# A change to a kernel

A Trainium2 kernel in raw Bass. Each change is traced through the code before it is run; then its result is given, and at the end why.

## The inputs

From the reference program:

~~~python
D_MODEL = 1024
BATCH = 1
SEQ = 256
DEPTH = 2
GRID_W = 64
CTX_LEN = 256
EPS = 1e-6
M_HEADS = 4
M_DH = D_MODEL // M_HEADS
M_WIDTH = M_HEADS * M_DH
M_CHUNK = 128
A_HEADS = 8
A_DH = D_MODEL // (2 * A_HEADS)
A_WIDTH = A_HEADS * 2 * A_DH
Q_BLOCK = 128
ROPE_BASE = 10000.0
H_WIDTH = D_MODEL
H_EMB = 33
H_FFN = 64
H_DECAY_MIN_PCT = 0.3
H_DECAY_MAX_PCT = 1.5
SHORT_CONV = 3
N_EXPERTS = 32
N_GROUPS = 4
TOPK_GROUPS = 1
TOP_K = 2
D_EXPERT = 512
MOE_BLOCK = 128
IN_SPLITS = (M_WIDTH, M_WIDTH, M_WIDTH, M_WIDTH, 4 * M_HEADS,
             A_WIDTH, A_WIDTH, A_WIDTH,
             H_WIDTH, H_WIDTH, H_WIDTH,
             3 * D_MODEL)
D_IN = sum(IN_SPLITS)
kernel_name = 'hybrid_mlstm_diffattn_hyena_moe_dit'
~~~

The reference program's inputs, by name, type and shape:

~~~text
x: float32 [1, 256, 1024]
c: float32 [1, 1024]
ctx: float32 [1, 256, 1024]
c_ctx: float32 [1024]
mod_w: float32 [2, 1024, 6144]
mod_b: float32 [2, 6144]
norm1_g: float32 [2, 1024]
norm2_g: float32 [2, 1024]
w_in: float32 [2, 1024, 13328]
merge_b: float32 [2, 3072]
m_conv_w: float32 [2, 3, 2048]
m_conv_b: float32 [2, 2048]
m_gate_b: float32 [2, 16]
m_norm_g: float32 [2, 256]
a_qnorm_g: float32 [2, 64]
a_knorm_g: float32 [2, 64]
a_lambda: float32 [2, 4, 64]
a_subln_g: float32 [2, 128]
h_conv_w: float32 [2, 3, 3072]
h_conv_b: float32 [2, 3072]
h_ffn_w1: float32 [2, 33, 64]
h_ffn_b1: float32 [2, 64]
h_ffn_w2: float32 [2, 64, 64]
h_ffn_b2: float32 [2, 64]
h_ffn_w3: float32 [2, 64, 2048]
h_freq: float32 [2, 64]
h_decay: float32 [2, 2048]
h_bias: float32 [2, 1024]
w_br_m: float32 [2, 1024, 1024]
w_br_a: float32 [2, 1024, 1024]
w_br_h: float32 [2, 1024, 1024]
w_out: float32 [2, 1024, 1024]
router_w: float32 [1024, 32]
router_b: float32 [32]
e_w1: float32 [2, 32, 1024, 512]
e_w3: float32 [2, 32, 1024, 512]
e_w2: float32 [2, 32, 512, 1024]
~~~

## The kernel

This version passes the check below. Parts that the changes do not touch are left out, as marked.

~~~python
import math
from contextlib import ExitStack, contextmanager
import numpy as np
import concourse.bass as bass
from concourse import mybir
P = 128
D = 1024
KC = D // P
SEQ = 256
NTOK = 2 * SEQ
DEPTH = 2
EPS = 1e-6
M_HEADS, M_DH = 4, 256
A_HEADS, A_DH = 8, 64
N_EXP, N_GRP, D_EXP, TOP_K = 32, 4, 512, 2
# ... lines 16 to 35 left out
N_COLS = 217
# ... lines 37 to 48 left out
class Early:
    def __init__(self, nc, n):
        self.sems = [nc.alloc_semaphore(f"early_in{i}") for i in range(n)]
# ... lines 52 to 57 left out
    def hand_over(self, sp, i, sem):
        sp.wait_ge(self.sems[i], self.counts[i])
        sp.sem_inc(sem, 16)
# ... lines 61 to 109 left out
def split_accumulate(pe, out, lhs, rhs, n, before=None):
# ... lines 111 to 124 left out
def gate_weights(K, branch, s):
    at = {2: (132, 140), 1: (164, 172), 0: (178, 186)}[branch][s]
    return halves(K, at, at + 4, KC * P, KC)
def value_weights(K, branch, s):
    at = {2: (148, 156), 1: (180, 188), 0: (170, 160)}[branch][s]
    return halves(K, at, at + 4, KC * P, KC)
def part_ahead(K, branch, part):
    s, at = ((0, slice(P, 2 * P)), (1, slice(P, 2 * P)), (0, slice(0, P)))[part]
# ... lines 133 to 135 left out
def round_ahead(act, K, branch, ahead, part):
    s, raw, (hi, lo) = part_ahead(K, branch, part)
    act.wait_ge(K.early.sems[s], K.early.counts[s])
    round_off(act, hi, raw).then_inc(ahead.rounded, 1)
def split_ahead(v, K, branch, ahead, part):
    s, raw, (hi, lo) = part_ahead(K, branch, part)
    v.wait_ge(ahead.rounded, part + 1)
    remainder(v, lo, raw, hi).then_inc(ahead.split, 1)
def gate_products(pe, K, l, branch, ahead, s, ks):
    t0, ns = spans(l)
    if 0 in ks:
        pe.wait_ge(ahead.split, s + 1)
# ... lines 148 to 153 left out
    if KC - 1 in ks:
        last.then_inc(ahead.done, 1)
# ... lines 156 to 203 left out
def stage_norm_filter(nc, K, l):
    first = l == 0
# ... lines 206 to 208 left out
    with stage(nc, *names) as (consts_in, late_consts_in, ones_set, tanh_done, silu_done, modulated, rows_copied, mod_turned, mod_step, layer_done, sin_in, sin_done,
# ... lines 210 to 212 left out
        zT, w1, w2, neg_t, _, _, delta, _ = (dst for dst, _ in filter_consts(K, l))
# ... lines 214 to 233 left out
        rows = K.f(166, 512)
        two_pi_lo = 2 * math.pi - two_pi_hi
        K.mix_ahead = following = Ahead(nc, f"hyena{l}")
# ... lines 237 to 239 left out
        def _(sp):
# ... lines 241 to 246 left out
            else:
                K.early.hand_over(sp, 3, consts_in)
                sp.sem_inc(late_consts_in, 16)
# ... lines 250 to 256 left out
        def _(pe):
# ... lines 258 to 265 left out
            def turn_modulation():
                pe.wait_ge(rows_copied, 1)
# ... lines 268 to 287 left out
            pe.matmul(K.ps[0:H_FFN, 0, 0:SEQ], w1, zT, start=True, stop=True).then_inc(layer_done, 1)
# ... lines 289 to 330 left out
        def _(v):
# ... lines 332 to 334 left out
            if first:
                v.memset(K.ones, 1.0).then_inc(ones_set, 1)
# ... lines 337 to 344 left out
                for n in range(DEPTH):
                    v.tensor_scalar(K.half_mb[:, n, :], K.cols[:, n, C_MB:C_MB + 24], 0.5, None, ALU.mult).then_inc(ones_set, 1)
# ... lines 347 to 393 left out
            if first:
# ... lines 395 to 401 left out
                for s in range(2):
                    v.scalar_tensor_tensor(out=K.gain[:, 0, 0, :, s], in0=K.mod[:, SC1:SC1 + KC, s], scalar=1.0,
                                           in1=K.cols[:, 0, C_N1:C_N1 + KC], op0=ALU.add, op1=ALU.mult).then_inc(mod_step, 1)
# ... lines 405 to 435 left out
        def _(act):
# ... lines 437 to 456 left out
            def keep(q):
                cs, ft, half = spectrum(q)
                act.wait_ge(spectra_done, q + 1)
                act.activation(K.spec[:, cs, ft, half * 512:half * 512 + 512], spectrum_bank(q), ACT.Copy).then_inc(copied, 1)
# ... lines 461 to 478 left out
            if first:
                act.wait_ge(modulated, FIRST_TILES)
                act.activation(rows, K.ps[:, 6, :], ACT.Copy).then_inc(rows_copied, 1)
# ... lines 482 to 495 left out
            def round_granule(j):
                K.early.wait(act, 0)
# ... lines 498 to 515 left out
def stage_hyena(nc, K, l):
    t0, ns = spans(l)
    nt = ns * SEQ
    names = ("tile_in0", "tile_in1", "tile_used", "projected", "centred", "convolved", "z_ready", "z_turned",
             "z_copied", "analysed", "mixed", "synthesised", "descaled", "unit_out", "chain", "w_rounded", "w_split")
    with stage(nc, *names) as (tile_in0, tile_in1, tile_used, projected, centred, convolved, z_ready, z_turned,
# ... lines 522 to 524 left out
        K.merge_ahead = ahead = Ahead(nc, f"merge{l}2")
# ... lines 526 to 547 left out
        def _(sp):
            def load(u, s):
                sp.dma_start(*hyena_tile(K, l, u, s)).then_inc(tile_in[s], 16)
            prefetch(sp, KC, load, lambda u: sp.wait_ge(w_split, u * 3 + 3), K.early, tile_in)
# ... lines 552 to 610 left out
        def _(act):
            act.sem_inc(descaled, 1)
            def weight(u, s, j, used=True):
# ... lines 614 to 617 left out
                elif s == 0 and j < 2:
                    act.sem_inc(w_rounded, 1)
# ... lines 620 to 624 left out
            def centre(u, s, j):
# ... lines 626 to 632 left out
                act.activation(out, projection(j, s), ACT.Identity, scale=K.cols[:, l, bass.ds(col, 1)],
                               bias=K.cols[:, l, bass.ds(u + (C_HCB + 8 * j), 1)]).then_inc(centred, 1)
            def copy_z(u):
                act.wait_ge(z_turned, u + 1)
                act.wait_ge(analysed, u)
                act.activation(ztok.rearrange("p t s c -> p s t c"),
                               turned.rearrange("p (s t c) -> p s t c", t=2, c=P), ACT.Copy).then_inc(z_copied, 1)
            def descale(u):
                act.wait_ge(synthesised, u + 1)
                act.wait_ge(unit_out, u + 2)
                act.activation(yc, back, ACT.Copy, scale=K.rn[:, bass.ds(u, 1)]).then_inc(descaled, 1)
# ... lines 644 to 668 left out
        def _(v):
            v.sem_inc(unit_out, 2)
# ... lines 671 to 673 left out
            for j in range(2):
                v.wait_ge(granules_ahead.split, j + 1)
                v.sem_inc(w_split, 1)
# ... lines 677 to 739 left out
def stage_merge(nc, K, l, branch, first):
    t0, ns = spans(l)
    nt = ns * SEQ
    order = {2: 0, 1: 1, 0: 2}[branch]
    with stage(nc, "tile_in0", "tile_in1", "cond_in", "cond_tanh", "cond_ready", "mod_in0", "mod_in1", "modulated", "mod_step", "first_rounded", "gate_split", "w_rounded", "w_split", "y_rounded", "y_split", "projected", "tanh_done", "gated",
# ... lines 745 to 749 left out
        ahead = K.merge_ahead
        K.mix_ahead = following = Ahead(nc, f"mix{l}{branch}")
# ... lines 752 to 761 left out
        bank = lambda s, j: gate_bank(branch, s) + j
# ... lines 763 to 798 left out
        def _(pe):
            pe.sem_inc(merged, 2)
# ... lines 801 to 812 left out
            pe.wait_ge(ahead.done, 2)
            pe.sem_inc(projected, 1)
# ... lines 815 to 834 left out
        def _(act):
# ... lines 836 to 863 left out
            K.early.wait(act, 0)
# ... lines 865 to 871 left out
            elif branch == 1:
                K.early.wait(act, 3)
# ... lines 874 to 881 left out
        def _(v):
# ... lines 883 to 888 left out
            if presplit:
                v.wait_ge(ahead.split, 3)
                v.sem_inc(w_split, 1)
# ... lines 892 to 903 left out
            def modulate(u, s):
# ... lines 905 to 907 left out
                for c in range(2):
                    for i, st in enumerate(streams):
                        products = w[:, c, :] if i else K.ps[:, 4 + 2 * c:6 + 2 * c, :].rearrange("p b n -> p (b n)")
                        v.scalar_tensor_tensor(out=products, in0=w[:, c, :], scalar=0.5, in1=cond[:, i, :], op0=ALU.mult, op1=ALU.mult,
                                               accum_out=K.mod[:, G1 + 2 * (mod_from + u) + c, st:st + 1]).then_inc(modulated, 1)
# ... lines 913 to 946 left out
            if (l, branch) in ((0, 0), (1, 1)):
                v.wait_ge(modulated, KC * 2 * ns)
                at = slice(G1, 48 + G1) if l == 0 else slice(48 + G1, 96)
                gains = ((0, 1, SC2, C_N2), (1, 0, SC1, C_N1)) if l == 0 else ((1, 1, SC2, C_N2),)
                for st in streams:
                    v.tensor_tensor(K.mod[:, at, st], K.mod[:, at, st], K.modb[:, at], ALU.add).then_inc(mod_step, 1)
                v.wait_ge(mod_step, ns)
                for gl, half, sc, g in gains:
                    for st in streams:
                        v.scalar_tensor_tensor(out=K.gain[:, gl, half, :, st], in0=K.mod[:, 48 * gl + sc:48 * gl + sc + KC, st], scalar=1.0,
                                               in1=K.cols[:, gl, g:g + KC], op0=ALU.add, op1=ALU.mult).then_inc(mod_step, 1)
# ... lines 958 to 961 left out
def stage_out(nc, K, l):
    t0, ns = spans(l)
    nt = ns * SEQ
    with stage(nc, "tile_in0", "tile_in1", "projected", "added", "squared", "summed", "w_rounded", "w_split", "y_rounded",
# ... lines 966 to 974 left out
        def _(sp):
            def load(u, s):
                sp.dma_start(*out_tile(K, l, u, s)).then_inc(tile_in[s], 16)
            prefetch(sp, KC // 2, load, lambda u: sp.wait_ge(w_split, u + 1), K.early, tile_in)
# ... lines 979 to 986 left out
        def _(pe):
            pe.sem_inc(added, 4 * ns)
# ... lines 989 to 1003 left out
        def _(act):
            def weights(u):
                s = u % 2
                act.wait_ge(tile_in[s], u // 2 * 16 + 16)
                if u == 0:
                    act.sem_inc(w_rounded, 1)
# ... lines 1010 to 1025 left out
        def _(v):
            def weights(u):
                v.wait_ge(w_rounded, u + 1)
                if u == 0:
                    v.wait_ge(tile_ahead.split, 1)
                    v.sem_inc(w_split, 1)
# ... lines 1032 to 1051 left out
def stage_attention(nc, K, l):
    t0, ns = spans(l)
    nt = ns * SEQ
# ... lines 1055 to 1061 left out
    with stage(nc, *names) as (consts_in, tile_in0, tile_in1, lam_step, lam_sum, q_projected, k_projected, v_projected,
# ... lines 1063 to 1067 left out
        K.merge_ahead = ahead = Ahead(nc, f"merge{l}1")
# ... lines 1069 to 1091 left out
        def _(sp):
# ... lines 1093 to 1095 left out
            prefetch(sp, KC, load, lambda u: sp.wait_ge(w_split, u * 3 + 3), K.early, tile_in)
# ... lines 1097 to 1102 left out
        def _(pe):
            def project_v(u, ks, wait=True):
# ... lines 1105 to 1164 left out
            def o_sums(u):
                pe.wait_ge(o_squared, u + 1)
                pe.wait_ge(roped, u * 2 + 2)
                pe.matmul(K.ps[:, 3, t0:], K.ones, osq[:, t0:], start=True, stop=True).then_inc(o_summed, 1)
# ... lines 1169 to 1194 left out
            pe.matmul(K.ps[:, 0, 0:2], K.ones[0:A_DH, :], prod, start=True, stop=True).then_inc(lam_sum, 1)
            pe.wait_ge(acts, 1)
            pe.wait_ge(values_ahead.done, 1)
            pe.sem_inc(v_projected, 1)
# ... lines 1199 to 1210 left out
        def _(act):
# ... lines 1212 to 1214 left out
            def weights(u, s, j, free):
# ... lines 1216 to 1219 left out
                if free is None and j < 2:
                    act.sem_inc(w_rounded, 1)
                else:
                    round_off(act, W[j][0], raw[s][:, j]).then_inc(w_rounded, 1)
            def copy_v(u):
                act.wait_ge(v_projected, u + 1)
                act.activation(vT, K.ps[:, 2, :], ACT.Copy).then_inc(vt_copied, 1)
            def values(u, s):
                act.wait_ge(v_turned, u + 1)
                act.activation(vt[s], K.ps[:, 2, :].rearrange("p (t d) -> p t d", d=P), ACT.Copy).then_inc(v_copied, 1)
# ... lines 1230 to 1240 left out
            def copy(u, n):
# ... lines 1242 to 1246 left out
                act.activation(wt[:, :, q0 % SEQ:q0 % SEQ + P],
                               K.ps[:, 6, 0:keys].rearrange("p (b q) -> p b q", q=P), ACT.Copy).then_inc(copied, 1)
# ... lines 1249 to 1305 left out
        def _(v):
            v.tensor_tensor(prod, K.lam4[:, l, 0:4:2], K.lam4[:, l, 1:4:2], ALU.mult).then_inc(lam_step, 1)
            v.tensor_scalar(gsub, K.cols[:, l, C_SUB:C_SUB + 1], 1.0 - lam_init, None, ALU.mult).then_inc(lam_step, 1)
            for j in range(2):
                v.wait_ge(values_ahead.split, j + 1)
                v.sem_inc(w_split, 1)
# ... lines 1312 to 1383 left out
def stage_mlstm(nc, K, l):
    t0, ns = spans(l)
    nt = ns * SEQ
# ... lines 1387 to 1392 left out
    with stage(nc, *names) as (raw_in0, raw_in1, w_rounded, w_split, qk_projected, centred, tapped, tanhed, qk_ready, v_projected,
# ... lines 1394 to 1404 left out
        first = [t0, t0, 0, 0]
# ... lines 1406 to 1410 left out
        K.merge_ahead = ahead = Ahead(nc, f"merge{l}0")
# ... lines 1412 to 1419 left out
        junk = K.f(126, 256)
# ... lines 1421 to 1449 left out
        def _(pe):
# ... lines 1451 to 1455 left out
            def gate_rows():
# ... lines 1457 to 1464 left out
                for r in range(8):
                    if r >= 3:
                        pe.wait_ge(copied, r - 2)
                    pe.matmul(K.ps[:, spread_bank(r), :], sel[:, r, :], M_all, start=True, stop=True).then_inc(spread, 1)
# ... lines 1469 to 1550 left out
        def _(act):
            def weights_after(h, i):
# ... lines 1553 to 1556 left out
                if g == 0:
                    act.wait_ge(gates_ahead.split, 2)
                    act.sem_inc(w_rounded, 1)
# ... lines 1560 to 1565 left out
            def prepare(h):
                def centre(j):
# ... lines 1568 to 1571 left out
                    act.activation(qk[j][:, j % 2, first[j]:], K.ps[:, j, first[j]:], ACT.Identity,
                                   scale=K.cols[:, l, bass.ds(col, 1)],
                                   bias=K.cols[:, l, bass.ds(h * 2 + (C_MCB + 8 * (j // 2) + j % 2), 1)]).then_inc(centred, 1)
# ... lines 1575 to 1588 left out
            def values(h):
# ... lines 1590 to 1592 left out
                for i in range(2):
                    act.activation(V[:, 2 * i:2 * i + 2, 0:256], K.ps[:, 4 + i, :].rearrange("p (t d) -> p t d", t=2),
                                   ACT.Copy).then_inc(v_copied, 1)
# ... lines 1596 to 1617 left out
            def spread_rows():
                for r in range(8):
                    act.wait_ge(spread, r + 1)
                    act.activation(K.neg_m[:, r, :], K.ps[:, spread_bank(r), :], ACT.Copy).then_inc(copied, 1)
            def root(h):
                act.preload_act_table_set(LN_EXP)
                for i, t in enumerate(tiles):
                    act.wait_ge(normed, h * NO + 2 * i + 2)
                    act.wait_ge(squared, h * NT + i)
                    act.activation(junk, K.hs[:, t, h, :], ACT.Square, accum_out=sums[:, h, i:i + 1]).then_inc(squared, 1)
# ... lines 1628 to 1659 left out
        def _(v):
            def weights_after(h, i):
# ... lines 1662 to 1664 left out
                if n == 0:
                    v.wait_ge(gates_ahead.split, 2)
                    v.sem_inc(w_split, 1)
# ... lines 1668 to 1670 left out
            def gate_scans():
                v.wait_ge(gates_ahead.done, 1)
                v.tensor_scalar(g, K.ps[:, GATE_BANK, :], K.cols[:, l, C_GB:C_GB + 1], None, ALU.add).then_inc(biased, 1)
# ... lines 1674 to 1734 left out
            def weights(h):
# ... lines 1736 to 1745 left out
                def bound(n):
# ... lines 1747 to 1753 left out
                    else:
                        v.sem_inc(bounded, 1)
# ... lines 1756 to 1769 left out
            def outputs(h):
                for n in range(0, NO, 4):
                    at = K.ps[:, 4:8, 256:257].rearrange("p (t d) a -> p t (d a)", d=2)
# ... lines 1773 to 1779 left out
                    v.tensor_tensor(dn, at, dn, ALU.max).then_inc(den_step, 1)
# ... lines 1781 to 1823 left out
def expert_tiles(K, l, e, s):
    up = lambda kib: K.f(kib, KC * D_EXP).rearrange("p (k f) -> p k f", k=KC)
    down = lambda kib: K.f(kib, 4 * D).rearrange("p (f d) -> p f d", f=4)
    places = (up(104 + 48 * s), up(120 + 48 * s), down(136 + 48 * s))
    return [(dst, K.A[w][l, bass.ds(e, 1)].rearrange("a p (k f) -> p (a k) f", k=k))
            for dst, w, k in zip(places, ("e_w1", "e_w3", "e_w2"), (KC, KC, 4))]
def stage_moe(nc, K, l):
    t0, ns = spans(l)
    nt = ns * SEQ
    T = nt // P
    A = TOP_K * nt
    SC = A // P
    S = SLOT // 2
# ... lines 1837 to 1849 stand in the diff
                               y_turned, combined, added, combine_step, chain):
        up_in = [[up_in0, up_in1], [up_in2, up_in3]]
        w2_in = [w2_in0, w2_in1]
        w1, w3, w2 = ([expert_tiles(K, l, 0, s)[i][0] for s in range(2)] for i in range(3))
        xg = [K.f(16 + 2 * s, KC * S).rearrange("p (k t) -> p k t", k=KC) for s in range(2)]
        th = [K.f(20 + s, HF) for s in range(2)]
        part, g = K.f(22, HF), K.f(23, HF)
        gT = [K.f(24 + s, HF).rearrange("p (j h t) -> p j h t", j=2, h=2) for s in range(2)]
        y = [K.f(26 + 2 * s, D // 2) for s in range(2)]
        xs = K.f(32 if l == 0 else 41, KC * (A + SLOT)).rearrange("p (k t) -> p k t", k=KC)
        ys = K.f(68, KC * (A + SLOT)).rearrange("p (k t) -> p k t", k=KC)
        dest = K.route[:, 0:2 * T].rearrange("p (t j) -> p t j", j=2)
# ... lines 1862 to 1873 stand in the diff
                                     start=(k == 0), stop=(k == KC - 1))
            return last
        def turn_gated(pe, s):
            for j in range(2):
                last = pe.transpose(K.ps[:, 4 * s, HF + j * P:HF + j * P + P], g[:, j * P:j * P + P], K.ident)
            return last
        def gated_turned(s):
            return K.ps[:, 4 * s, HF:2 * HF].rearrange("p (j h t) -> p j h t", j=2, h=2)
# ... lines 1882 to 1887 left out
        def turn_back(pe, s):
            for m in range(4):
                last = pe.transpose(K.ps[:, 4 * s + 3, m * P:m * P + P], y[s][:, m * P:m * P + P], K.ident)
# ... lines 1891 to 1894 left out
        with nc.Block() as block:
# ... lines 1896 to 1905 left out
            place = lambda n: (n % T, slice(n // T * 512, n // T * 512 + 512))
# ... lines 1907 to 1922 left out
            def _(sp):
                K.early.hand_over(sp, 3, consts_in)
                K.early.hand_over(sp, 0, up_in[0][0])
                sp.sem_inc(up_in[0][1], 16)
                K.early.hand_over(sp, 1, w2_in0)
                for i in range(3 - ns):
# ... lines 1929 to 1934 stand in the diff
                keep_busy(pe, K, 3, 7 if ns == 2 else 4)
                pe.wait_ge(consts_in, 16)
                for k in range(KC):
                    pe.wait_ge(normed, (k + 1) * ns)
# ... lines 1939 to 1946 left out
                def turn(n):
                    i, hf = n % T, n // T
                    for c in range(4):
                        k = 4 * hf + c
                        last = pe.transpose(turn_bank(n)[:, c * P:c * P + P], K.H[:, k, t0 + i * P:t0 + i * P + P], K.ident)
                    last.then_inc(h_turned, 1)
                for m, n in enumerate(early_turns):
# ... lines 1954 to 1956 left out
                    if ns == 2 and m == 0:
                        pe.wait_ge(logits_copied, 1)
                        pe.transpose(K.ps[:, 5, 0:P], logit_rows, K.ident).then_inc(logits_turned, 1)
# ... lines 1960 to 1966 left out
                def gather(n):
# ... lines 1968 to 1972 left out
                    if n >= 4:
                        pe.wait_ge(gathered, n - 3)
                    for q in range(2 * T):
                        if d == 0 and q % 2 == 0:
                            pe.wait_ge(onehot, c * T + q // 2 + 1)
                        last = pe.matmul(K.ps[:, 4 + n % 4, :], (h_hi, h_lo)[q % 2][:, q // 2, d * P:d * P + P],
                                         oh[:, q // 2, c * 512:c * 512 + 512], start=(q == 0), stop=(q == 2 * T - 1))
                    last.then_inc(sorted_, 1)
# ... lines 1981 to 1992 left out
            def _(act):
# ... lines 1994 to 2004 left out
                if ns == 2:
                    act.activation(logit_rows, K.ps[:, 4, 0:P], ACT.Copy).then_inc(logits_copied, 1)
# ... lines 2007 to 2010 left out
                for m, n in enumerate(turns):
                    act.wait_ge(h_turned, m + 1)
                    i, d = place(n)
                    act.activation(h_hi[:, i, d], turn_bank(n), ACT.Copy).then_inc(h_copied, 1)
                for n in range(KC * A // 512):
                    d, c = n % KC, n // KC
                    act.wait_ge(sorted_, n + 1)
                    act.activation(xs[:, d, c * 512:c * 512 + 512], K.ps[:, 4 + n % 4, :], ACT.Copy).then_inc(gathered, 1)
                act.wait_ge(gathered, KC * A // 512)
            @block.vector
            def _(v):
# ... lines 2022 to 2066 left out
                def rest(n):
                    v.wait_ge(h_copied, turns.index(n) + 1)
# ... lines 2069 to 2081 left out
                for c in range(A // 512):
                    at = slice(c * 512, c * 512 + 512)
                    for i in range(T):
                        do(v.tensor_scalar(oh[:, i, at], slot_iota[:, at], dest[:, i, 0:1], None, ALU.is_equal))
                        v.scalar_tensor_tensor(out=oh[:, i, at], in0=slot_iota[:, at], scalar=dest[:, i, 1:2], in1=oh[:, i, at].bitcast(F32),
                                               op0=ALU.is_equal, op1=ALU.add).then_inc(onehot, 1)
# ... lines 2088 to 2095 left out
                do(v.scalar_tensor_tensor(out=ovr, in0=ovr, scalar=float(S), in1=cum, op0=ALU.mult, op1=ALU.add))
                do(v.tensor_scalar(le, cumb, K.pidx, None, ALU.is_le))
                do(v.tensor_reduce(eb[:, 0:1], le, AX.X, ALU.add))
                do(v.tensor_scalar(eb[:, 0:1], eb[:, 0:1], float(N_EXP - 1), None, ALU.min))
                do(v.tensor_scalar(le, K.iota, eb[:, 0:1], None, ALU.is_equal))
                do(v.tensor_tensor(le, le, ovr, ALU.mult))
                do(v.tensor_reduce(eb[:, 1:2], le, AX.X, ALU.add))
                do(v.tensor_scalar(eb[:, 2:3], K.pidx, -float(S), -float(S + A), ALU.mult, ALU.add))
                do(v.tensor_tensor(eb[:, 1:2], eb[:, 1:2], eb[:, 2:3], ALU.add))
                do(v.tensor_tensor(eb[:, 3:4], cumb[:, N_EXP - 1:N_EXP], K.pidx, ALU.is_gt))
                do(v.tensor_tensor(eb[:, 1:2], eb[:, 1:2], eb[:, 3:4], ALU.mult))
                v.tensor_scalar(eb[:, 1:2], eb[:, 1:2], float(A), None, ALU.add).then_inc(starts_ready, 1)
                do(v.tensor_copy(ints[:, START:START + 32], start[0:1, :]))
                do(v.tensor_copy(ints[:, OVER_N:OVER_N + 1], cumb[0:1, N_EXP - 1:N_EXP]))
                v.wait_ge(starts_turned, 1)
                do(v.tensor_copy(ints[:, OVER_E:OVER_E + 16], K.ps[0:1, 0, P:P + 16]))
                do(v.tensor_copy(ints[:, OVER_S:OVER_S + 16], K.ps[0:1, 0, 2 * P:2 * P + 16]))
                v.wait_ge(onehot, T * A // 512)
        with nc.Block() as block:
            number = lambda eng: eng.value_load(ints[0:1, OVER_N:OVER_N + 1], min_val=0, max_val=n_over)
# ... lines 2116 to 2127 stand in the diff
                if ns == 2:
                    load_up(sp, 1, 1, 1)
                    load_down(sp, 1, 1)
                with sp.Fori(0, MID // 2 - 1) as i:
                    for s in range(2):
                        body(i * 2 + s, s)
                n = number(sp)
                for sem in (half_up, up, down_done):
                    sp.wait_ge(sem, MID - 1)
                for sem in (o_half, o_up, o_down):
                    sp.sem_inc(sem, 1)
                with sp.Fori(0, n_over) as b:
                    with sp.If(n > b):
                        e = sp.value_load(ints[0:1, bass.ds(b + OVER_E, 1)], min_val=0, max_val=N_EXP - 1)
                        for (dst, src), used, landed in zip(expert_tiles(K, l, e, 0), (o_half, o_up, o_down), (o_in1, o_in3, o_in2)):
# ... lines 2143 to 2149 stand in the diff
            @block.tensor
            def _(pe):
                pe.sem_inc(stored, 2)
                def back(e, s):
# ... lines 2154 to 2164 stand in the diff
                    turn_gated(pe, s).then_inc(g_turned, 1)
                    pe.wait_ge(g_copied, e + 1)
                    pe.wait_ge(w2_in[s], (e - s) * 8 + 16)
# ... lines 2168 to 2174 stand in the diff
                    back(at + MID - 1, 1)
                half_of_experts(0)
                n = number(pe)
                pe.wait_ge(stored, MID + 1)
                with pe.Fori(0, n_over) as b:
                    with pe.If(n > b):
                        pe.wait_ge(o_in1, b * 16 + 16)
                        pe.wait_ge(o_taken, b + 1)
                        raise_half(pe, 0, 0, range(KC)).then_inc(o_half, 1)
                        pe.wait_ge(o_in3, b * 16 + 16)
                        raise_half(pe, 0, 1, range(KC)).then_inc(o_up, 1)
# ... lines 2186 to 2194 left out
                half_of_experts(MID)
            @block.scalar
            def _(act):
                act.preload_act_table(ACT.Exp)
                def expert(e, s):
                    act.wait_ge(half_up, e + 1)
                    act.activation(th[s], K.ps[:, 4 * s, 0:HF], ACT.Tanh, scale=0.5).then_inc(tanh_done, 1)
                    act.wait_ge(g_turned, e + 1)
# ... lines 2203 to 2211 stand in the diff
                    with act.If(n > b):
                        act.wait_ge(o_half, b + 2)
                        act.wait_ge(o_step, b + 1)
                        act.activation(th[0], K.ps[:, 0, 0:HF], ACT.Tanh, scale=0.5).then_inc(o_tanh, 1)
                        act.wait_ge(o_turned, b + 1)
                        act.activation(gT[0], gated_turned(0), ACT.Copy).then_inc(o_copied, 1)
                        act.wait_ge(o_down, b + 2)
                        act.wait_ge(o_back, b + 1)
                        act.activation(y[0], K.ps[:, 2, :], ACT.Copy).then_inc(o_out, 1)
                act.wait_ge(o_back, n + 1)
                with act.Fori(0, MID // 2) as i:
                    for s in range(2):
                        expert(i * 2 + (MID + s), s)
            @block.vector
            def _(v):
# ... lines 2227 to 2234 left out
                def expert(e, s, first=False, then=True):
                    v.wait_ge(tanh_done, e + 1)
                    v.scalar_tensor_tensor(out=part, in0=th[s], scalar=1.0, in1=K.ps[:, 4 * s, 0:HF], op0=ALU.add,
                                           op1=ALU.mult).then_inc(gate_step, 1)
                    v.wait_ge(up, e + 1)
                    v.wait_ge(gate_step, e + 1)
                    v.scalar_tensor_tensor(out=g, in0=part, scalar=0.5, in1=K.ps[:, 4 * s + 1, 0:HF], op0=ALU.mult,
                                           op1=ALU.mult).then_inc(gated, 1)
                    if not first:
                        store(e - 1, 1 - s)
                    if then:
                        take(e + 2, s)
                    v.wait_ge(g_turned, e + 1)
                def half_of_experts(at, extra=None):
                    take(at, 0)
# ... lines 2250 to 2257 stand in the diff
                    expert(at + MID - 2, 0, then=False)
                    expert(at + MID - 1, 1, then=False)
                    store(at + MID - 1, 1)
                half_of_experts(0)
                v.wait_ge(stored, MID + 2)
                n = number(v)
                v.sem_inc(o_step, 1)
                v.sem_inc(o_stored, 1)
                v.sem_inc(o_back, 1)
                with v.Fori(0, n_over) as b:
                    with v.If(n > b):
# ... lines 2269 to 2272 left out
                        v.scalar_tensor_tensor(out=part, in0=th[0], scalar=1.0, in1=K.ps[:, 0, 0:HF], op0=ALU.add,
# ... lines 2274 to 2276 left out
                        v.scalar_tensor_tensor(out=g, in0=part, scalar=0.5, in1=K.ps[:, 1, 0:HF], op0=ALU.mult,
                                               op1=ALU.mult).then_inc(o_gated, 1)
                        v.wait_ge(o_back, b + 2)
                        v.wait_ge(o_stored, b + 1)
                        keep(v, 0, r).then_inc(o_stored, 1)
                half_of_experts(MID, n)
# ... lines 2283 to 2293 stand in the diff
                if l + 1 < DEPTH:
                    for dst, src in filter_consts(K, l + 1):
# ... lines 2296 to 2323 stand in the diff
                        v.scalar_tensor_tensor(out=y_lo[:, c, at], in0=K.ps[:, n % 2, :], scalar=w_slot[:, c:c + 1], in1=y_hi[:, c, at].bitcast(F32),
                                               op0=ALU.mult, op1=ALU.subtract).then_inc(y_split, 1)
                for d in range(KC):
                    v.wait_ge(combined, d + 1)
                    for q in range(2 - ns, 2):
                        v.scalar_tensor_tensor(out=K.X[:, d, q * SEQ:q * SEQ + SEQ], in0=K.ps[:, 2 + d % banks, q * SEQ - t0:q * SEQ - t0 + SEQ],
                                               scalar=K.mod[:, 48 * l + G2 + d, q:q + 1], in1=K.X[:, d, q * SEQ:q * SEQ + SEQ],
                                               op0=ALU.mult, op1=ALU.add).then_inc(added, 1)
# ... lines 2332 to 2340 stand in the diff
                        if n >= 2:
                            pe.wait_ge(y_split, n - 1)
                        for k in range(4):
                            last = pe.transpose(K.ps[:, n % 2, k * P:k * P + P], ys[:, 4 * hf + k, c * P:c * P + P], K.ident)
                        last.then_inc(y_turned, 1)
                def products(c, d):
                    out = K.ps[:, 2 + d % banks, 0:nt]
                    for n, y in enumerate((y_hi, y_lo)):
                        last = pe.matmul(out, y[:, c, d * P:d * P + P], pt[:, c, :], start=(c == n == 0), stop=(c == SC - 1 and n == 1))
                    if c == SC - 1:
                        last.then_inc(combined, 1)
                turn(0)
                pe.wait_ge(rows_copied, 4)
                for c in range(SC):
                    if c + 1 < SC:
                        turn(c + 1)
                    pe.wait_ge(pt_ready, c + 1)
                    pe.wait_ge(y_split, 2 * c + 2)
                    for d in range(banks):
                        products(c, d)
                for d in range(banks, KC):
                    pe.wait_ge(added, (d - banks + 1) * ns)
                    for c in range(SC):
# ... lines 2364 to 2372 stand in the diff
                    act.activation(y_hi[:, n // 2, n % 2 * 512:n % 2 * 512 + 512], K.ps[:, n % 2, :], ACT.Copy,
                                   scale=w_slot[:, n // 2:n // 2 + 1]).then_inc(y_rounded, 1)
def stage_result(nc, K):
    with stage(nc, "result_out") as (result_out,), nc.Block() as block:
# ... lines 2377 to 2381 left out
def build(nc, A):
    K = Core(A)
    LEFT.clear()
    with ExitStack() as ctx:
        sb = lambda n, s, d=F32: ctx.enter_context(nc.sbuf_tensor(n, s, d))
# ... lines 2387 to 2389 left out
        def place(kib, n):
            at = int(kib * 256)
            assert at + n <= CUT * 256 or at >= CUT * 256, (kib, n)
            return low[:, at:at + n] if at < CUT * 256 else high[:, at - CUT * 256:at - CUT * 256 + n]
# ... lines 2394 to 2397 left out
        K.f, K.r = place, rounded_at
        K.i = lambda kib, n: place(kib, n).bitcast(I32)
        K.ring = lambda s, n=3072: place(64 + 12 * s, n)
        chunked = lambda kib: K.f(kib, KC * NTOK).rearrange("p (k t) -> p k t", k=KC)
        K.X, K.H, K.Y, K.YB = chunked(0), chunked(16), chunked(32), chunked(48)
        K.dft = K.f(172, 4 * 2 * SEQ).rearrange("p (c t n) -> p c t n", c=4, t=2)
        K.spec = K.f(180, 2 * 2 * D).rearrange("p (c f n) -> p c f n", c=2, f=2)
        K.neg_m = K.f(132, 8 * NTOK).rearrange("p (r t) -> p r t", r=8)
        K.gate_cols = K.f(148, 2 * 4 * 36).rearrange("p (j t r) -> p j t r", j=2, t=4)
        K.masks = K.f(150, 2 * 2 * SEQ).rearrange("p (d b t) -> p d b t", d=2, b=2)
        K.hs = K.f(154, 4 * D).rearrange("p (t h c) -> p t h c", t=4, h=M_HEADS)
        K.og = K.YB
        K.Hhi, K.Hlo = (K.r(kib, KC * NTOK).rearrange("p (k t) -> p k t", k=KC) for kib in (16, 88))
        ident = sb("ident", [P, P]); K.ident = ident[:, :]
        ones = sb("ones", [P, P]); K.ones = ones[:, :]
        group64 = sb("group64", [P, P]); K.group64 = group64[:, :]
        rot = sb("rot", [P, P]); K.rot = rot[:, :]
        before = sb("before", [P, P]); K.before = before[:, :]
        iota = sb("iota", [P, 32]); K.iota = iota[:, :]
        cols = sb("cols", [P, DEPTH * N_COLS]); K.cols = cols[:, :].rearrange("p (l n) -> p l n", l=DEPTH)
# ... lines 2418 to 2423 left out
        pidx = sb("pidx", [P, 1]); K.pidx = pidx[:, :]
# ... lines 2425 to 2427 left out
        ps = ctx.enter_context(nc.psum_tensor("ps", [P, 8, 512], F32))
        K.ps = ps[:, :, :]
        K.early = Early(nc, 4)
        K.first = Transfers(nc, "first_in", 12)
# ... lines 2432 to 2481 left out
def lay_out(inp):
# ... lines 2483 to 2493 left out
    cols = np.zeros((DEPTH, P, N_COLS), f)
# ... lines 2495 to 2555 left out
~~~

## The check

Each version is built for the chip and then run in the instruction-level simulator with its race detector on. The run must end, and the outputs must be finite and agree with the reference within bounds. A version can fail by a data race, a semaphore race, a deadlock, NaN or inf, wrong values, a read of memory that it has not written, or a refusal by the build. The simulator fills memory that was never written with NaN and refuses most reads of bytes that still belong to an earlier tile.

## Change 1, to the kernel above

~~~diff
--- before.py
+++ after.py
@@ -1837,13 +1837,13 @@
     HF = D_EXP // 2
     n_over = (A - 1) // (S + 1)
     names = ("rooted", "scaled", "normed", "h_split", "slots_ready", "rows_made", "rows_copied", "diags", "w_ready", "pt_ready", "y_rounded", "y_split", "consts_in", "logits", "logits_copied", "logits_turned", "exped", "routed", "counted", "h_turned",
-             "h_copied", "onehot", "gathered", "sorted_", "starts_turned", "starts_ready",
+             "h_copied", "onehot", "gathered", "sorted_", "starts_turned", "starts_ready", "early_in",
              "o_in1", "o_in3", "o_in2", "o_taken", "o_half", "o_up", "o_tanh", "o_step", "o_gated", "o_turned", "o_copied", "o_down", "o_out", "o_back", "o_stored",
              "up_in0", "up_in1", "up_in2", "up_in3", "w2_in0", "w2_in1",
              "taken", "half_up", "up", "tanh_done", "gate_step", "gated", "g_turned", "g_copied", "down_done", "y_out", "y_back", "stored",
              "y_turned", "combined", "added", "combine_step", "chain")
     with stage(nc, *names) as (rooted, scaled, normed, h_split, slots_ready, rows_made, rows_copied, diags, w_ready, pt_ready, y_rounded, y_split, consts_in, logits, logits_copied, logits_turned, exped, routed, counted, h_turned,
-                               h_copied, onehot, gathered, sorted_, starts_turned, starts_ready,
+                               h_copied, onehot, gathered, sorted_, starts_turned, starts_ready, early_in,
                                o_in1, o_in3, o_in2, o_taken, o_half, o_up, o_tanh, o_step, o_gated, o_turned, o_copied, o_down, o_out, o_back, o_stored,
                                up_in0, up_in1, up_in2, up_in3, w2_in0, w2_in1,
                                taken, half_up, up, tanh_done, gate_step, gated, g_turned, g_copied, down_done, y_out, y_back, stored,
@@ -1862,12 +1862,50 @@
         wsel = K.route[:, 8:8 + 2 * T].rearrange("p (t j) -> p t j", j=2)
         ints = K.ints
         START, OVER_E, OVER_S, OVER_N = 0, 32, 48, 64
+        ahead = ns == 1
+        EARLY = N_EXP // 2 + 1
+        early_up = expert_tiles(K, l, EARLY, 1)[0][1], K.f(88, KC * D_EXP).rearrange("p (k f) -> p k f", k=KC)
+        pt = K.r(32, SC * nt).rearrange("p (c t) -> p c t", c=SC)
+        rows = K.f(36 if ahead else 48, 4 * nt).rearrange("p (r t) -> p r t", r=4)
+        diag = K.f(61 if ahead else 56, 4 * nt).rearrange("p (r t n) -> p r t n", r=4, t=T)
+        slot_of, w_first, w_second, w_slot = (K.f((65 if ahead else 64) + 0.25 * n, SC) for n in range(4))
+        junk = [K.f(66 + n, nt) if ahead else K.f(66 - 10 * n, nt) for n in range(2)]
+        row_bank = lambda r: K.ps[:, 1 + 4 * (r % 2), HF:HF + nt] if ahead else K.ps[:, 2 + r, 0:nt]
+        def number_slots(v):
+            for c in range(SC):
+                v.tensor_scalar(slot_of[:, c:c + 1], K.pidx, float(c * P), None, ALU.add).then_inc(slots_ready, 1)
+        def spread(v):
+            for r, cols in enumerate((dest[:, :, 0:1], dest[:, :, 1:2], wsel[:, :, 0:1], wsel[:, :, 1:2])):
+                v.tensor_tensor(diag[:, r], K.ident.rearrange("p (a n) -> p a n", a=1).to_broadcast([P, T, P]), cols.to_broadcast([P, T, P]),
+                                ALU.mult).then_inc(diags, 1)
+        def make_rows(pe):
+            for r in range(4):
+                pe.wait_ge(diags, r + 1)
+                if ahead and r >= 2:
+                    pe.wait_ge(rows_copied, r - 1)
+                pe.matmul(row_bank(r), K.ones, diag[:, r].rearrange("p t n -> p (t n)"), start=True, stop=True).then_inc(rows_made, 1)
+        def copy_rows(act):
+            for r in range(4):
+                act.wait_ge(rows_made, r + 1)
+                act.activation(rows[:, r, :], row_bank(r), ACT.Copy).then_inc(rows_copied, 1)
+        def weigh(v, c):
+            v.wait_ge(w_ready, c)
+            for j, w in enumerate((w_first, w_second)):
+                v.scalar_tensor_tensor(out=junk[j], in0=rows[:, j, :], scalar=slot_of[:, c:c + 1], in1=rows[:, 2 + j, :], op0=ALU.is_equal,
+                                       op1=ALU.mult, accum_out=w[:, c:c + 1]).then_inc(combine_step, 1)
+            v.wait_ge(combine_step, 3 * c + 2)
+            v.tensor_tensor(w_slot[:, c:c + 1], w_first[:, c:c + 1], w_second[:, c:c + 1], ALU.add).then_inc(w_ready, 1)
+        def place_slots(v, c):
+            v.tensor_scalar(pt[:, c, :], rows[:, 0, :], slot_of[:, c:c + 1], None, ALU.is_equal).then_inc(combine_step, 1)
+            v.wait_ge(combine_step, 3 * c + 3)
+            v.scalar_tensor_tensor(out=pt[:, c, :], in0=rows[:, 1, :], scalar=slot_of[:, c:c + 1], in1=pt[:, c, :].bitcast(F32),
+                                   op0=ALU.is_equal, op1=ALU.add).then_inc(pt_ready, 1)
         def load_up(sp, e, s, i):
             sp.dma_start(*expert_tiles(K, l, e, s)[i]).then_inc(up_in[s][i], 16)
         def load_down(sp, e, s):
             sp.dma_start(*expert_tiles(K, l, e, s)[2]).then_inc(w2_in[s], 16)
-        def raise_half(pe, s, i, ks):
-            w = (w1, w3)[i][s]
+        def raise_half(pe, s, i, ks, w=None):
+            w = (w1, w3)[i][s] if w is None else w
             for k in ks:
                 for h in range(2):
                     last = pe.matmul(K.ps[h * S:h * S + S, 4 * s + i, 0:HF], xg[s][:, k, :], w[:, k, h * HF:h * HF + HF],
@@ -1929,6 +1967,7 @@
                     load_up(sp, 1, 1, i)
                 if ns == 1:
                     load_down(sp, 1, 1)
+                    sp.dma_start(early_up[1], early_up[0]).then_inc(early_in, 16)
                 clear_left(sp)
             @block.tensor
             def _(pe):
@@ -2116,12 +2155,15 @@
             MID = N_EXP // 2
             @block.sync
             def _(sp):
-                def body(e, s, freed=None):
+                def body(e, s, freed=None, early=False):
                     for i, sem in enumerate((half_up, up, down_done)):
                         sp.wait_ge(sem, e + 1)
                         if freed is not None:
                             sp.wait_ge((o_half, o_up, o_down)[i], freed)
-                        if i < 2:
+                        if early and i == 0:
+                            sp.wait_ge(early_in, 16)
+                            sp.sem_inc(up_in[s][i], 16)
+                        elif i < 2:
                             load_up(sp, e + 2, s, i)
                         else:
                             load_down(sp, e + 2, s)
@@ -2143,7 +2185,7 @@
                             sp.wait_ge(used, b + 1)
                             sp.dma_start(dst, src).then_inc(landed, 16)
                 body(MID - 2, 0, n + 1)
-                body(MID - 1, 1)
+                body(MID - 1, 1, early=ahead)
                 with sp.Fori(0, MID // 2 - 1) as i:
                     for s in range(2):
                         body(i * 2 + (MID + s), s)
@@ -2154,11 +2196,11 @@
                     pe.wait_ge(y_out, e + 1)
                     pe.wait_ge(stored, e + 1)
                     turn_back(pe, s).then_inc(y_back, 1)
-                def expert(e, s, first=False):
+                def expert(e, s, first=False, early=False):
                     pe.wait_ge(taken, e + 1)
                     for i in range(2):
                         pe.wait_ge(up_in[s][i], (e - s) * 8 + 16)
-                        raise_half(pe, s, i, range(KC)).then_inc((half_up, up)[i], 1)
+                        raise_half(pe, s, i, range(KC), early_up[1] if early and i == 0 else None).then_inc((half_up, up)[i], 1)
                     if not first:
                         back(e - 1, 1 - s)
                     pe.wait_ge(gated, e + 1)
@@ -2168,7 +2210,9 @@
                     lower(pe, s).then_inc(down_done, 1)
                 def half_of_experts(at):
                     expert(at, 0, first=True)
-                    expert(at + 1, 1)
+                    expert(at + 1, 1, early=ahead and at + 1 == EARLY)
+                    if ahead and at == 0:
+                        make_rows(pe)
                     with pe.Fori(0, MID // 2 - 1) as i:
                         for s in range(2):
                             expert(i * 2 + (at + 2 + s), s)
@@ -2203,9 +2247,17 @@
                     act.activation(gT[s], gated_turned(s), ACT.Copy).then_inc(g_copied, 1)
                     act.wait_ge(down_done, e + 1)
                     act.activation(y[s], K.ps[:, 4 * s + 2, :], ACT.Copy).then_inc(y_out, 1)
-                with act.Fori(0, MID // 2) as i:
+                if ahead:
                     for s in range(2):
-                        expert(i * 2 + s, s)
+                        expert(s, s)
+                    copy_rows(act)
+                    with act.Fori(0, MID // 2 - 1) as i:
+                        for s in range(2):
+                            expert(i * 2 + (s + 2), s)
+                else:
+                    with act.Fori(0, MID // 2) as i:
+                        for s in range(2):
+                            expert(i * 2 + s, s)
                 n = number(act)
                 act.wait_ge(y_back, MID)
                 with act.Fori(0, n_over) as b:
@@ -2250,8 +2302,17 @@
                     take(at + 1, 1)
                     if extra is not None:
                         v.wait_ge(o_stored, extra + 1)
+                    elif ahead:
+                        number_slots(v)
+                        spread(v)
                     expert(at, 0, first=True)
                     expert(at + 1, 1)
+                    if ahead and extra is None:
+                        v.wait_ge(slots_ready, SC)
+                        v.wait_ge(rows_copied, 4)
+                        for c in range(SC):
+                            weigh(v, c)
+                            place_slots(v, c)
                     with v.Fori(0, MID // 2 - 2) as i:
                         for s in range(2):
                             expert(i * 2 + (at + 2 + s), s)
@@ -2283,11 +2344,6 @@
                 v.wait_ge(stored, N_EXP + 2)
         with nc.Block() as block:
             y_hi, y_lo = (K.r(kib, SC * D).rearrange("p (c d) -> p c d", c=SC) for kib in (104, 136))
-            pt = K.r(32, SC * nt).rearrange("p (c t) -> p c t", c=SC)
-            rows = K.f(48, 4 * nt).rearrange("p (r t) -> p r t", r=4)
-            diag = K.f(56, 4 * nt).rearrange("p (r t n) -> p r t n", r=4, t=T)
-            slot_of, w_first, w_second, w_slot = (K.f(64 + 0.25 * n, SC) for n in range(4))
-            junk = [K.f(66 - 10 * n, nt) for n in range(2)]
             banks = 6
             @block.sync
             def _(sp):
@@ -2296,28 +2352,15 @@
                         K.early.issue(sp, 3, dst, src)
             @block.vector
             def _(v):
+                if not ahead:
+                    number_slots(v)
+                    spread(v)
+                    v.wait_ge(slots_ready, SC)
+                    v.wait_ge(rows_copied, 4)
                 for c in range(SC):
-                    v.tensor_scalar(slot_of[:, c:c + 1], K.pidx, float(c * P), None, ALU.add).then_inc(slots_ready, 1)
-                for r, cols in enumerate((dest[:, :, 0:1], dest[:, :, 1:2], wsel[:, :, 0:1], wsel[:, :, 1:2])):
-                    v.tensor_tensor(diag[:, r], K.ident.rearrange("p (a n) -> p a n", a=1).to_broadcast([P, T, P]), cols.to_broadcast([P, T, P]),
-                                    ALU.mult).then_inc(diags, 1)
-                v.wait_ge(slots_ready, SC)
-                v.wait_ge(rows_copied, 4)
-                def weigh(c):
-                    v.wait_ge(w_ready, c)
-                    for j, w in enumerate((w_first, w_second)):
-                        v.scalar_tensor_tensor(out=junk[j], in0=rows[:, j, :], scalar=slot_of[:, c:c + 1], in1=rows[:, 2 + j, :], op0=ALU.is_equal,
-                                               op1=ALU.mult, accum_out=w[:, c:c + 1]).then_inc(combine_step, 1)
-                    v.wait_ge(combine_step, 3 * c + 2)
-                    v.tensor_tensor(w_slot[:, c:c + 1], w_first[:, c:c + 1], w_second[:, c:c + 1], ALU.add).then_inc(w_ready, 1)
-                def place(c):
-                    v.tensor_scalar(pt[:, c, :], rows[:, 0, :], slot_of[:, c:c + 1], None, ALU.is_equal).then_inc(combine_step, 1)
-                    v.wait_ge(combine_step, 3 * c + 3)
-                    v.scalar_tensor_tensor(out=pt[:, c, :], in0=rows[:, 1, :], scalar=slot_of[:, c:c + 1], in1=pt[:, c, :].bitcast(F32),
-                                           op0=ALU.is_equal, op1=ALU.add).then_inc(pt_ready, 1)
-                for c in range(SC):
-                    weigh(c)
-                    place(c)
+                    if not ahead:
+                        weigh(v, c)
+                        place_slots(v, c)
                     for n in (2 * c, 2 * c + 1):
                         at = slice(n % 2 * 512, n % 2 * 512 + 512)
                         v.wait_ge(y_rounded, n + 1)
@@ -2332,9 +2375,8 @@
                 v.wait_ge(added, KC * ns)
             @block.tensor
             def _(pe):
-                for r in range(4):
-                    pe.wait_ge(diags, r + 1)
-                    pe.matmul(K.ps[:, 2 + r, 0:nt], K.ones, diag[:, r].rearrange("p t n -> p (t n)"), start=True, stop=True).then_inc(rows_made, 1)
+                if not ahead:
+                    make_rows(pe)
                 def turn(c):
                     for hf in range(2):
                         n = 2 * c + hf
@@ -2364,9 +2406,8 @@
                         products(c, d)
             @block.scalar
             def _(act):
-                for r in range(4):
-                    act.wait_ge(rows_made, r + 1)
-                    act.activation(rows[:, r, :], K.ps[:, 2 + r, 0:nt], ACT.Copy).then_inc(rows_copied, 1)
+                if not ahead:
+                    copy_rows(act)
                 for n in range(2 * SC):
                     act.wait_ge(y_turned, n + 1)
                     act.wait_ge(w_ready, n // 2 + 1)
~~~

### Trace

1. Hunks in order.
- Names: adds semaphore `early_in` to the tuple and to the unpacking at the matching place.
- Helpers: `ahead` (ns == 1), `EARLY` = 17, `early_up` at 88 KiB. `pt`, `rows`, `diag`, `slot_of`, `w_*` and `junk` move out of the third block, all but `pt` and `junk[0]` with new places when ahead. `row_bank` uses banks 1 and 5, upper halves. `raise_half` gains `w`.
- First block, SP: one more DMA into 88 KiB, incrementing `early_in`.
- Second block, SP: `body(MID - 1, 1, early=ahead)` replaces one load by a wait and a `sem_inc`.
- Second block, PE: `expert` may read `early_up[1]`; `make_rows` follows expert 1.
- Second block, ACT: experts 0 and 1 are peeled, then `copy_rows`.
- Second block, DVE: `number_slots`, `spread`, then `weigh` and `place_slots` after expert 1.
- Third block: the same work is kept only under `not ahead`.

2. Sizes for ns == 1: nt = 256, T = 2, A = 512, SC = 4, HF = 256. The `xg` spacing of 2 KiB and the two output halves of S partitions fit S = 64, SLOT = 128. In KiB: `xg` to `y` fill 16–30; `pt` 32–36; `rows` 36–40; `xs` 41 + 20 = 61; `diag` 61–65; the four SC columns 65–66; `junk` 66–68; `ys` 68–88; `early_up` 88–104; expert tiles 104–200. Nothing among the printed second-block places overlaps. Does `place` refuse a range across CUT? At ns == 2, `xs` occupies 32–68 and `ys` 68–104 in single calls, so CUT lies inside neither, and all new ranges lie inside one of these.

3. Is the early DMA well formed? `early_up` is (source, destination), and `sp.dma_start(early_up[1], early_up[0])` passes destination first. The source is `expert_tiles(K, l, 17, 1)[0][1]`, the e_w1 source that `load_up` would use; the destination is [128, 8, 512] F32. It runs while the first block works. The definitions of `h_hi`, `h_lo`, `oh` and other scratch there are left out, so their places at ns == 1 cannot be set down. `xs` and `ys` end below 88, and the expert tiles begin at 104.

4. The weight handoff. For e = 15, s = 1, SP waits `half_up >= 16`, then `early_in >= 16`, then `sp.sem_inc(up_in[1][0], 16)`. PE's expert 17 waits (17 - 1) * 8 + 16 = 144, nine increments of 16; experts 1, 3, ..., 15 give eight and this gives the ninth. The eighth was consumed before `half_up` reached 16, so no two increments are outstanding together. The Trainium skill's DMA page says only the full 16 means the data landed; SP waits for exactly that. PE selects the early tile when `at + 1 == EARLY`, 16 + 1 = 17, and only i == 0. Expert 19 loads to 152 after `half_up >= 18`. The middle count is right and later trips do not shift.

5. Could the new waits form a cycle? DVE issues take 0, take 1, four `slots_ready` and four `diags`, then experts 0 and 1. PE finishes expert 1 after `gated >= 2`, `g_copied >= 2` and the w2 wait. ACT finishes expert 1 after `down_done >= 2`. PE row 0 needs `diags` 1, already issued without any PE dependency. Rows 0 and 1 go out; row 2 needs `rows_copied >= 1`, row 3 needs 2; ACT copies each after `rows_made`. DVE then passes `rows_copied >= 4`. Each dependence points backwards, so the program advances. ACT's remaining trips are i * 2 + (s + 2), i = 0..6: experts 2 to 15. With the two peeled, that is sixteen.

6. DVE steps. `weigh(0)` increments `combine_step` to 2, waits 3 * 0 + 2, and forms `w_slot`; `place_slots(0)` takes it to 3, waits 3, then adds. For c = 3, `weigh` waits `w_ready >= 3`, `combine_step` goes 9 to 11, then 12. `junk` reuse at c + 1 follows `w_ready >= c`, which followed both writers. `slot_of` is read after `slots_ready >= 4`. `rows` has all four rows by `rows_copied >= 4`. The instructions and operand memories are the former ones, with all SBUF operands starting at partition 0.

7. Third-block readers: `w_slot`, `pt` and `rows` are the same closures. `pe.wait_ge(rows_copied, 4)`, `pt_ready` and `w_ready` are already satisfied at ns == 1, and the semaphores belong to the stage. `y_hi` at 104–120 and `y_lo` at 136–152 avoid 32–36 and 65–66. At ns == 2 the order of calls and the banks 2 + r are unchanged.

8. PSUM before `make_rows`. Row 0 writes bank 1, columns 256–511; row 1 bank 5. DVE's last reads of banks 1 and 5 are the `g` instructions of experts 0 and 1, which carry `gated`; PE had waited `gated >= 2`. Their up sums are complete, so clearing the bank's bits with `start=True` harms nothing; expert 2 starts again at k == 0. Row 2 waits for the copy of row 0, row 3 for the copy of row 1. The operands are [128,128] and [128,256], within one bank.

9. PSUM after `make_rows`. Is ACT's copy of row 2 out of bank 1 ordered before expert 2's up products write bank 1, columns 0–255? PE's expert 2 waits `taken >= 3`, set by `take(e + 2, s)` inside DVE expert 0, and `up_in`, whose loads follow `up >= 1`. Neither includes `rows_copied >= 3`. Row 3 asks only for 2. No printed semaphore orders this pair. The bytes are disjoint, but the Trainium skill's PSUM page guards by bank × quadrant, so a checker of ordering by bank would object.

10. How near in time? After row 2, PE issues row 3 and then sixteen matmuls with N = 256 for expert 2 into bank 0 before touching bank 1. At the warm rate of about N / 2.4 ns each, even a single pass gives roughly 1.7 µs. ACT's copy of 256 columns from PSUM is (172 + 256) / 1.2, about 360 ns. ACT is in `copy_rows` at that point with nothing between. The accesses should not overlap, though this is spacing and not an order. For row 3 in bank 5, expert 3 follows PE's `gated >= 3`, which needs ACT's expert 2 `tanh_done` after `copy_rows`; the row 3 copy precedes it in the queue, and this closes that pair.

11. Weighing. Counts, shapes and second-block places hold. The riskiest access is expert 2's write into bank 1 beside ACT's copy of row 2: disjoint columns and a wide time gap, but no semaphore. The second risk is 88 KiB in the first block, whose users are left out. A byte-wise race check, or one on actual overlap, accepts the bank access; an ordering check per bank would report a data race. The forecast leans to a pass, with a data race as the main alternative; the weight handoff itself is closed by `sp.wait_ge(early_in, 16)`.

Verdict before the run: it passes the check (chance of passing: 62 in 100).

### Result

The version failed with a data race.

~~~text
PsumBankConflict: PSUM bank conflict (core 0): PE WRITE(ps) and the earlier Activation READ(ps) both use PSUM bank 1, partitions 0-31, and nothing orders them: the earlier instruction is Activation instruction #1340 and engine PE is only synchronized with Activation instructions through #1339.
Prior Instruction I-18702 : ACT Activation wait:S[rows_made_0]>=3 out=[dt.float32@low_arena_set+9728:[[26624, 128], [1, 256]]] in=[dt.float32@ps_set+768:[[4096, 128], [1, 256]], 0, 1, 0] func=ActivationFunctionType.Copy  update:S[rows_copied_0]++1
Current Instruction I-18264 :  PE Matmult wait:S[up_in1_0]>=R[PE_tmp_18244] out=[dt.float32@ps_set+512:[[4096, 64], [1, 256]]] in=[dt.float32@high_arena_set+4096:[[24576, 128], [1, 256]], dt.float32@low_arena_set+4096:[[26624, 128], [1, 64]]] start_tensor_calc=True stop_tensor_calc=False tile_size=(128, 64) tile_position=(0, 0) 
~~~

## Trying a fix

Step 9 found this fault. ACT #1340, waiting `rows_made` 3, reads row 2 at `ps` +768; PE's matmul writes +512, both in bank 1. PE must wait for that copy before expert 2; waiting for `rows_copied` 4 after `make_rows` covers bank 5 too.

~~~diff
--- before.py
+++ after.py
@@ -2214,4 +2214,5 @@
                     if ahead and at == 0:
                         make_rows(pe)
+                        pe.wait_ge(rows_copied, 4)
                     with pe.Fori(0, MID // 2 - 1) as i:
                         for s in range(2):
~~~

After the fourth copy, neither bank 1 nor bank 5 has an outstanding ACT read, so expert 2 and expert 3 may write. No cycle arises: before `copy_rows`, ACT needs only PE's finished experts 0 and 1, and each copy needs a row already issued. The count ends at four. The remaining risk is a fault hidden behind this one, such as the second-block places beside overflow scratch; that risk looks small. Chance of passing: 84 in 100.

The patched version passed the check.

The pass confirms that the bank 1 conflict is gone and shows no deadlock; the patched version was not run on a chip. The wait is a cure, but adds slightly more order than this pair needs: `rows_copied` 3 would do, and bank 5 was already ordered through `gated`. It gives up overlap of row 3's copy with expert 2's first matmuls. The early load and the moved work stay.

## Why change 1 failed

The Trainium skill's PSUM page decides: accesses by two engines must be ordered per bank and 32-partition quadrant, whatever the columns. Before the change, the rows went to banks `2 + r` in the third block, and `pe.wait_ge(rows_copied, 4)` stood before its products.

On a chip, overlap would raise `PSUM_COLLISION` and corrupt data, as that page states for disjoint columns. Whether these two would meet in time is not run: row 3 and the gate products stand between, but nothing enforces the gap.

The trace in hindsight. Step 9 found the pair and wrote "No printed semaphore orders this pair". Step 10's "The accesses should not overlap, though this is spacing and not an order" is an estimate of time that the run neither confirms nor refutes. The error is in step 11, which let that estimate carry the forecast. It leaned on a check of bytes or of actual overlap, although the check runs a race detector and step 9 had itself cited the rule by bank × quadrant.

Step 10's closing of bank 5 is right: expert 3 follows PE's expert 2 wait on `gated`, which needs ACT's `tanh_done` behind the row 3 copy in ACT's queue. Step 4 miscounts one value: expert 19 waits for (19 - 1) * 8 + 16 = 160 on `up_in[1][0]`, the tenth increment of 16, not 152; its conclusion that later trips do not shift still holds. Step 6 is off by one on `junk`: `weigh` for chunk c + 1 waits for `w_ready` c + 1, and a count of c shows only that the writers of chunk c - 1 are done; the reuse is ordered all the same. The trace's other named risk, the 88 KiB landing place, drew no complaint in the patched version.

To carry over. When work is moved so that it borrows half of a PSUM bank used by a running loop, find what puts the loop's next access to that bank and those 32-partition quadrants after the borrower's last access by another engine. It may be one semaphore or a chain of waits and queue order; disjoint columns and a long time gap are not an order.
